# A change to a kernel

A Trainium2 kernel in raw Bass. Each change is traced through the code before it is run; then its result is given, and at the end why.

## The inputs

From the reference program:

~~~python
D_MODEL = 1024
BATCH = 1
SEQ = 512
DEPTH = 2
DEC_BATCH = 8
DEC_SEQ = 1
PAST_LEN = 1024
PAGE_SIZE = 128
HEAD_DIM = 64
N_FOX_HEADS = 8
N_RET_HEADS = 8
FOX_WIDTH = N_FOX_HEADS * HEAD_DIM
RET_WIDTH = N_RET_HEADS * HEAD_DIM
EVEN_IN = 3 * FOX_WIDTH + N_FOX_HEADS + 4 * RET_WIDTH
CONV_WIDTH = 3
D_FF = 2816
Q_BLOCK = 128
RET_CHUNK = 128
RET_ANGLE_BASE = 10000.0
N_EVEN = (DEPTH + 1) // 2
N_ODD = DEPTH // 2
N_MOD = 9
DEEPNORM_ALPHA = (2.0 * DEPTH) ** 0.25
DEEPNORM_BETA = (8.0 * DEPTH) ** -0.25
LN_EPS = 1e-5
GN_EPS = 1e-6
kernel_name = "fox_retnet_shortconv_macaron_deepnorm_adaln_step"
_drawn_inputs = setup_inputs
def setup_inputs(seed: int = 0) -> dict:
    key = jax.random.key(seed)
    k = jax.random.split(key, 24)
    def nrm(kk, shape, scale):
        return jax.random.normal(kk, shape, jnp.float32) * scale
    n_pages = PAST_LEN // PAGE_SIZE
    used = DEC_BATCH * n_pages
    n_phys = used + max(1, used // 4)
    page_table = jax.random.permutation(k[0], n_phys)[:used].reshape(DEC_BATCH, n_pages).astype(jnp.int32)
    d = D_MODEL
    return {
        "x_prompt": nrm(k[1], (BATCH, SEQ, d), 1.0),
        "x_sample": nrm(k[2], (DEC_BATCH, DEC_SEQ, d), 1.0),
        "cache_k": nrm(k[3], (N_EVEN, n_phys, PAGE_SIZE, N_FOX_HEADS, HEAD_DIM), 1.0),
        "cache_v": nrm(k[4], (N_EVEN, n_phys, PAGE_SIZE, N_FOX_HEADS, HEAD_DIM), 1.0),
        "cache_logf": jax.nn.log_sigmoid(3.0 + nrm(k[5], (N_EVEN, n_phys, PAGE_SIZE, N_FOX_HEADS), 1.0)),
        "state_ret": nrm(k[6], (N_EVEN, DEC_BATCH, N_RET_HEADS, HEAD_DIM, HEAD_DIM), 0.5),
        "state_conv": nrm(k[7], (N_ODD, DEC_BATCH, CONV_WIDTH - 1, d), 1.0),
        "page_table": page_table,
        "c_prompt": nrm(k[8], (BATCH, d), 1.0),
        "c_sample": nrm(k[9], (DEC_BATCH, d), 1.0),
        "w_ada": nrm(k[10], (DEPTH, d, N_MOD * d), 0.5 * d ** -0.5),
        "b_ada": nrm(k[11], (DEPTH, N_MOD * d), 0.01),
        "w_ffn_in": nrm(k[12], (DEPTH, 2, d, 2 * D_FF), d ** -0.5),
        "w_ffn_out": nrm(k[13], (DEPTH, 2, D_FF, d), DEEPNORM_BETA * D_FF ** -0.5),
        "ln_g": 1.0 + nrm(k[14], (DEPTH, 3, d), 0.01),
        "ln_b": nrm(k[15], (DEPTH, 3, d), 0.01),
        "w_in_even": nrm(k[16], (N_EVEN, d, EVEN_IN), d ** -0.5),
        "b_forget": 3.0 + nrm(k[17], (N_EVEN, N_FOX_HEADS), 0.5),
        "w_out_even": nrm(k[18], (N_EVEN, d, d), DEEPNORM_BETA * d ** -0.5),
        "w_in_odd": nrm(k[19], (N_ODD, d, 3 * d), d ** -0.5),
        "conv_w": nrm(k[20], (N_ODD, CONV_WIDTH, d), CONV_WIDTH ** -0.5),
        "w_out_odd": nrm(k[21], (N_ODD, d, d), DEEPNORM_BETA * d ** -0.5),
    }
def setup_inputs(seed=0):
    import zlib
    import numpy as np
    out = dict(_drawn_inputs(seed))
    spreads = {}
    factors = {'cache_k': 3.452, 'cache_logf': 23.76}
    for name, (base, spread) in spreads.items():
        noise = np.random.default_rng([zlib.crc32(name.encode()), seed]).standard_normal(out[name].shape)
        drawn = base * np.exp(spread * noise) if base else spread * noise
        out[name] = __import__('jax').numpy.asarray(drawn.astype(out[name].dtype))
    for name, factor in factors.items():
        out[name] = (out[name] * factor).astype(out[name].dtype)
    return out
~~~

## The kernel

This version passes the check below. Parts that the changes do not touch are left out, as marked.

~~~python
import concourse.bass as bass
from concourse import mybir
from contextlib import ExitStack
import numpy as np
D = 1024
KT = D // 128
SEQ = 512
NS = 8
HP, HS = SEQ // 2, NS // 2
HT = HP + HS
NTOK = SEQ + NS
DFF = 2816
FT = DFF // 128
FH = FT // 2
NSUB = 6
MT = 3 * KT
# ... lines 17 to 29 left out
NADA = 3
ADA_W = 256
GROUPS = MT * 128 // ADA_W
GATE_GROUP = 2 * D // ADA_W
PIECES = {2: ((0, 1), (2,), (3, 4), (5,)), 1: ((0, 1, 2), (3, 4, 5))}
FFN = (0, 2, 3, 5)
EVEN, ODD = 1, 4
# ... lines 37 to 44 left out
def host_tables():
# ... lines 46 to 49 left out
    sel = np.zeros((128, 8, 128), f)
    for r in range(8):
        sel[r, r, :] = 1
    delta = np.zeros((128, 8, 8), f)
# ... lines 54 to 57 left out
    for m in range(4):
        gdec[:64, m] = np.exp(lg[2 * m])
        gdec[64:, m] = np.exp(lg[2 * m + 1])
    tail = np.zeros((128, 4, 8), f)
    for j in range(4):
        for h in range(8):
            tail[:, j, h] = np.exp((f(SEQ - 1.0) - (128 * j + p).astype(f)) * lg[h])
    heads = np.zeros((128, 544), f)
    for m in range(4):
        heads[:64, m * 8 + 2 * m] = heads[64:, m * 8 + 2 * m + 1] = 1.0 / HD
        heads[2 * m, 32 + m * 128:32 + m * 128 + 64] = heads[2 * m + 1, 32 + m * 128 + 64:32 + m * 128 + 128] = 1
    bd = np.zeros((128, 128), f)
# ... lines 70 to 79 stand in the diff
    causal = np.where(p[None, :] <= p[:, None], f(0), f(-1e30)).astype(f)
    perm = np.zeros((128, 128), f)
    for d in range(128):
        perm[d, (d + 32) % 64 + 64 * (d // 64)] = 1
    inv = (f(1.0) / (f(10000.0) ** np.linspace(0.0, 1.0, 32, dtype=f))).astype(f)
    pos = np.concatenate([np.arange(SEQ), np.full(NS, NPG * PAGE)]).astype(f)
    ang = (pos[:, None] * inv[None, :]).astype(f).T
    cos = np.tile(np.cos(ang), (4, 1)).astype(f)
    sin = np.concatenate([-np.sin(ang), np.sin(ang)] * 2, axis=0).astype(f)
    even = np.concatenate([tri, strict, causal, perm, cos, sin], axis=1)
    decay = np.zeros((NH, 128, SEQ), f)
# ... lines 91 to 94 left out
def build_step(nc, a, out, last=NSUB):
# ... lines 96 to 103 left out
    with ctx:
        top = [(nc.sbuf_base + 31) // 32 * 32]
        def region(size):
            at = top[0]
# ... lines 108 to 110 left out
        def put(name, shape, dt, at):
            return nc.alloc_sbuf_tensor_at(name, shape, dt, offset=at)
        def new(name, shape, dt=F32):
            size = 4
            for s in shape[1:]:
                size *= s
            return put(name, shape, dt, region(size))
        def sem(name):
            return ctx.enter_context(nc.semaphore(name))
        x = new("x", [128, KT, 2, HT])
        R_H = region(2 * 4 * KT * NTOK)
        h_hi = put("h_hi", [128, KT, 2, HT], F32R, R_H)
        h_lo = put("h_lo", [128, KT, 2, HT], F32R, R_H + 4 * KT * NTOK)
        R_HID = region(2 * 4 * FT * NTOK)
        hid_hi = put("hid_hi", [128, FT, 2, HT], F32R, R_HID)
        hid_lo = put("hid_lo", [128, FT, 2, HT], F32R, R_HID + 4 * FT * NTOK)
        raw = new("raw", [128, 2, FH, 128])
        w_hi = new("w_hi", [128, 2, FH, 128], F32R)
# ... lines 129 to 138 stand in the diff
        p_rows = put("p_rows", [128, 4, 128], F32, R_H + 16384)
        s_rows = put("s_rows", [NS, D], F32, R_H + 16384 + 2048)
        ada_first = put("ada_first", [128, 4, KT, 512], F32, R_HID + 4 * KT * NTOK)
        ada_fifth = put("ada_fifth", [128, KT, 512], F32, R_ADA)
        h32 = put("h32", [128, KT, 2, HT], F32, R_HID)
        y_rows = put("y_rows", [128, 4, D], F32, R_HID)
        ys_rows = put("ys_rows", [NS, D], F32, R_HID + 16384)
# ... lines 146 to 154 left out
        res = new("res", [128, 1710])
        ident, ones, mean_w = res[:, 0:128], res[:, 128:256], res[:, 256:384]
        lane, gdec = res[:, 384:385], res[:, 385:389]
        tail = res[:, 389:421].rearrange("p (j h) -> p j h", j=4)
# ... lines 159 to 170 stand in the diff
        samp_t = new("samp_t", [128, KT, 8])
        eps_ln = new("eps_ln", [128, 1])
        LN_G, LN_B, CONV_W, C_AT = 144, 192, 256, 280
        QF, KF, VF, QR, KR, VR, GR = range(0, 28, 4)
        proj = put("proj", [128, 28, NTOK], F32, R_HID)
        R_TOK = R_HID + 28 * 4 * NTOK
        kf_tok, vf_tok, vr_tok, kr_tok = (put(t, [128, 4, FOXW], F32, R_TOK + 8192 * u)
                                          for u, t in enumerate(("kf_tok", "vf_tok", "vr_tok", "kr_tok")))
# ... lines 179 to 238 left out
        ps = ctx.enter_context(nc.psum_tensor("ps", [128, 8, 512], F32))
# ... lines 240 to 248 left out
        cond_ready = sem("cond_ready")
# ... lines 250 to 255 left out
        ada_full = [sem(f"ada_full{k}") for k in range(NADA)]
        ada_used = sem("ada_used")
# ... lines 258 to 280 left out
        h32_done = sem("h32_done")
        h32_samp = sem("h32_samp")
        samp_mod = sem("samp_mod")
# ... lines 284 to 291 stand in the diff
        y_t = sem("y_t")
        y_copied = sem("y_copied")
        stored = sem("stored")
        named = {}
        def ev(name):
            if name not in named:
                named[name] = sem(name)
            return named[name]
# ... lines 300 to 306 left out
        def store(eng, dst, src):
            eng.dma_start(dst, src).then_inc(stored, 16)
# ... lines 309 to 314 left out
        def is_first(i):
            return isinstance(i, int) and i == 0
# ... lines 317 to 333 left out
        def ada_view(n):
            return w_view(a["w_ada"][n // 3])[:, :, (n % 3) * MT * 128:(n % 3 + 1) * MT * 128]
        def first_ada(g):
            return ada_fifth[:, :, :] if g == 4 else ada_first[:, g % 5]
        def centre(eng, n, part):
            eng.wait_ge(mean_ready, n + 1)
            for t in range(*((0, CENTRE), (CENTRE, KT if n + 1 == last else KT - 1))[part]):
# ... lines 341 to 352 stand in the diff
            pool.wait_ge(mod_steps, mod_steps_before(n) + (5 if n else 2))
            if n == 0:
                pool.wait_ge(x_copied, KT + 1)
# ... lines 356 to 366 left out
        def _(sp):
            def chunk(c, k, src, kt):
                if not (isinstance(c, int) and c < 2):
                    sp.wait_ge(chunk_cut, c - 1)
                sp.dma_start(raw[:, k, 0:kt, :], src).then_inc(raw_full[k], 16)
            def pieces(n, i, pieces_now):
# ... lines 373 to 379 stand in the diff
                                 ).then_inc(ada_full[q % NADA], 16)
            def even_loads(chunk):
                c0 = chunks_before(EVEN)
                for k in range(2):
                    chunk(c0 + k, k, even_in[:, :, k * 128:(k + 1) * 128], KT)
# ... lines 385 to 402 left out
                sp.wait_ge(ada_used, MT * 2)
# ... lines 404 to 453 left out
            sp.dma_start(res[:, :], a["t_res"]).then_inc(consts_in, 16)
# ... lines 455 to 464 left out
            def first(g):
                sp.dma_start(first_ada(g), ada_view(0)[:, :, g * 512:(g + 1) * 512]).then_inc(first_full[g], 16)
# ... lines 467 to 477 left out
            for n in range(last):
# ... lines 479 to 514 left out
                if n == ODD:
                    sp.wait_ge(ev("tail_rows_ready"), 2)
# ... lines 517 to 531 left out
        def _(pool):
            def even_pool():
                pool.wait_ge(chunk_used, chunks_before(EVEN) + 28)
# ... lines 535 to 538 left out
                    pool.wait_ge(ev("later_ready"), NPG - 1 - g)
                    pool.tensor_tensor(later[:, :, g:g + 1], later[:, :, g + 1:g + 2], past[:, :, g + 1:g + 2], ALU.add
                                       ).then_inc(ev("later_ready"), 1)
                pool.wait_ge(ev("tables_in"), 16)
# ... lines 543 to 548 stand in the diff
                pool.wait_ge(hi_cut, c + 1)
                pool.tensor_tensor(w_lo[:, k, 0:kt, :], raw[:, k, 0:kt, :], w_hi[:, k, 0:kt, :].bitcast(F32),
                                   ALU.subtract).then_inc(chunk_cut, 1)
            for n in range(last):
                for second in (False, True):
# ... lines 554 to 558 left out
                    if second:
                        if n == EVEN:
                            for m in range(4):
                                pool.wait_ge(ev("hn_sq_done"), m + 1)
                                pool.wait_ge(ev("gate_silu"), m + 1)
                                pool.tensor_tensor(proj[:, VR + m], proj[:, VR + m], proj[:, GR + m], ALU.mult
                                                   ).then_inc(ev("hn_gated"), 1)
                        per_tile = count // KT
                        def second_body(i):
# ... lines 568 to 575 stand in the diff
                        if n:
                            centre(pool, n - 1, 1)
                        modulate_samples(pool, n)
                        with pool.Fori(1, count // 2) as i:
                            body(i)
                        if n == EVEN:
                            even_pool()
            centre(pool, last - 1, 1)
        @block.tensor
        def _(pe):
            def product(c, k, q, kt, hi, lo, kt0=0, start=True, stop=True, between=None):
                pe.wait_ge(chunk_cut, c + 1)
                for t in range(kt):
                    if between:
                        between(t)
                    for step, (w, v) in enumerate(((w_hi, hi), (w_hi, lo), (w_lo, hi))):
# ... lines 592 to 594 left out
                                           stop=stop and t == kt - 1 and step == 2)
                mm.then_inc(chunk_used, 1)
            def turn_group(n, g):
# ... lines 598 to 618 stand in the diff
                pe.wait_ge(chunk_cut, c + 2)
                for u in range(KT + LAG):
                    for k, t, q in ((0, u, q0), (1, u - LAG, q1)):
# ... lines 622 to 625 left out
                        for step, (w, v) in enumerate(((w_hi, h_hi), (w_hi, h_lo), (w_lo, h_hi))):
# ... lines 627 to 635 left out
            for k, r in ((0, 128), (1, 112), (2, 96), (3, 128)):
                mm = pe.transpose(ps[:, 0, k * 128:k * 128 + r], p_rows[0:r, k, :], ident[0:r, 0:r])
            mm.then_inc(params_t, 1)
# ... lines 639 to 645 stand in the diff
            def first_turned(g):
                pe.wait_ge(rows_copied, g + 1)
                for q in range(4 * g, 4 * g + 4):
                    pe.transpose(ps[:, 6 if g < 4 else 7, q * 9:q * 9 + 9],
                                 ada_rows[:, g % 4, (q % 4) * 128:(q % 4) * 128 + 128], ident[0:9, 0:9]).then_inc(ada_used, 1)
            pe.wait_ge(cond_ready, 1)
# ... lines 652 to 688 left out
            def even_pe():
# ... lines 690 to 695 left out
                pe.wait_ge(mod_steps, mod_steps_before(EVEN + 1))
# ... lines 697 to 801 left out
                def score(h, j):
                    r, m = slice(64 * (h % 2), 64 * (h % 2) + 64), h // 2
                    if j == 0:
                        if h:
                            pe.wait_ge(ev("bias_done"), 4 * h)
                        pe.matmul(ps[:, 6, :], sel[:, h, :], c_heads[:, :], start=True, stop=True).then_inc(ev("c_spread"), 1)
# ... lines 808 to 810 left out
                    if j < 4:
                        pe.matmul(ps[:, u % 2, 0:(j + 1) * 128], proj[r, QF + m, j * 128:(j + 1) * 128],
                                  proj[r, KF + m, 0:(j + 1) * 128], start=True, stop=True).then_inc(ev("scores_done"), 1)
                    else:
                        k = j - 4
                        pe.matmul(ps[:, u % 2, 0:SEQ - k * 128], proj[r, KR + m, k * 128:(k + 1) * 128],
                                  proj[r, QR + m, k * 128:SEQ], start=True, stop=True).then_inc(ev("scores_done"), 1)
# ... lines 818 to 920 left out
            for n in range(last):
                if n in FFN:
# ... lines 923 to 943 left out
                    def body(i):
                        for j in range(2):
                            for k in range(2):
                                if k == 0 and not (n == 0 and is_first(i)):
                                    pe.wait_ge(drained, 2 * (KT * n + i * 2 + j - 1))
                                now = PIECES[2][2 * j + k] if n + 1 < last else ()
# ... lines 950 to 958 left out
                else:
                    if n == EVEN:
                        even_pe()
                        hi, lo = h_hi, h_lo
                    else:
                        odd_pe()
                        hi, lo = mix_hi, mix_lo
                    def body(i):
                        for k in range(2):
                            pe.wait_ge(drained, 2 * (KT * n + i * 2 + k - 1))
                            now = PIECES[1][k] if n + 1 < last else ()
# ... lines 970 to 993 left out
        def _(act):
# ... lines 995 to 1013 left out
            def modulate_act(n):
                m = n % 2
                act.wait_ge(mod_steps, mod_steps_before(n) + (5 if n else 2))
                for t in range(KT):
# ... lines 1018 to 1023 left out
                    act.activation(h_hi[:, t], h32[:, t], ACT.Identity).then_inc(h_hi_done, 1)
            def cut(c, k, kt):
# ... lines 1026 to 1028 left out
                act.activation(w_hi[:, k, 0:kt, :], raw[:, k, 0:kt, :], ACT.Identity).then_inc(hi_cut, 1)
            def even_act():
                c0 = chunks_before(EVEN)
                def body(i, more=True):
                    for k in range(2):
# ... lines 1034 to 1039 left out
                        act.activation(tile[:, 0:SEQ].rearrange("p (h c) -> p h c", h=2), ps[:, 2 * k:2 * k + 2, 0:HP],
                                       ACT.Identity).then_inc(ev("copied"), 1)
                        act.activation(tile[:, SEQ:NTOK].rearrange("p (h c) -> p h c", h=2), ps[:, 2 * k:2 * k + 2, HP:HT],
                                       ACT.Identity).then_inc(ev("copied"), 1)
# ... lines 1044 to 1046 left out
                act.activation(fg_hi[:, :, :], w_fg[:, :, :], ACT.Identity).then_inc(ev("fg_cut"), 1)
# ... lines 1048 to 1052 left out
                act.activation(q_s[:, :], ps[0:NS, 4, :], ACT.Identity).then_inc(ev("q_s_ready"), 1)
# ... lines 1054 to 1058 left out
                for b in range(NS):
                    act.wait_ge(ev("q_spread"), b + 1)
                    act.activation(q_all[:, b, :], ps[:, 4 + 2 * (b % 2), :], ACT.Identity).then_inc(ev("q_spread_copied"), 1)
# ... lines 1062 to 1079 left out
                for m in range(4):
                    act.activation(proj[:, GR + m], proj[:, GR + m], ACT.Silu).then_inc(ev("gate_silu"), 1)
                act.wait_ge(ev("c_made"), 1)
                act.activation(c_cols[:, :, :].rearrange("p j h -> p (j h)"), ps[:, 5, 0:4 * NH], ACT.Identity).then_inc(ev("c_copied"), 1)
                act.activation(c_heads[:, :], ps[0:NH, 6, :], ACT.Identity).then_inc(ev("c_copied"), 1)
                for u, rows in enumerate((k_s, v_s, vr_s)):
                    act.wait_ge(ev("s_rows_t"), u + 1)
                    act.activation(rows[:, :], ps[0:NS, 4 + u, :], ACT.Identity).then_inc(ev("tok_copied"), 1)
                act.wait_ge(ev("ret_state_made"), 1)
                for t in range(2):
                    r = slice(64 * t, 64 * t + 64)
                    act.activation(ret_state[r, :, :], ps[r, 7, :].rearrange("p (m c) -> p m c", m=4)[:, :, 64 * t:64 * t + 64],
                                   ACT.Identity).then_inc(ev("ret_state_ready"), 1)
# ... lines 1093 to 1095 left out
                act.activation(sm["new"][:, :], sm["new"][:, :], ACT.Exp).then_inc(ev("s_exp"), 1)
                act.wait_ge(ev("ret_s_made"), 1)
                for t in range(2):
                    r = slice(64 * t, 64 * t + 64)
                    act.activation(proj[r, VR:VR + 4, SEQ:NTOK], ps[r, t, 256:288].rearrange("p (m b) -> p m b", m=4),
                                   ACT.Identity).then_inc(ev("ret_s_copied"), 1)
# ... lines 1102 to 1133 left out
                for m in range(4):
# ... lines 1135 to 1137 left out
                    act.activation(hn_sq[:, m % 2, :], proj[:, VR + m], ACT.Square).then_inc(ev("hn_sq_done"), 1)
# ... lines 1139 to 1142 left out
                for t in range(KT):
                    if t >= 4:
                        act.wait_ge(ev("hn_scaled"), t - 3)
                    act.activation(h_hi[:, t, :, 0:HP], mixed_tile(t)[:, 0:SEQ].rearrange("p (h c) -> p h c", h=2),
                                   ACT.Identity).then_inc(ev("cat_hi"), 1)
                act.wait_ge(ev("fox_s_done"), 1)
                for u, first in enumerate((VF, VR)):
                    act.activation(h_hi[:, 4 * u:4 * u + 4, :, HP:HT],
                                   proj[:, first:first + 4, SEQ:NTOK].rearrange("p t (h c) -> p t h c", h=2),
                                   ACT.Identity).then_inc(ev("cat_hi"), 1)
                for k in range(2):
                    cut(chunks_before(EVEN, True) + k, k, KT)
            def odd_act():
                c0 = chunks_before(ODD)
                def body(i):
                    for j in range(2):
# ... lines 1159 to 1164 left out
                        act.activation(cg[:, :, :], pair(0), ACT.Identity).then_inc(ev("cg_copied"), 1)
                        cut(c0 + i * 6 + q + 4, q % 2, KT)
                        act.wait_ge(ev("conv_steps"), m * 12 + 11)
                        act.activation(mix_hi[:, bass.ds(m, 1)].rearrange("p a h c -> p (a h) c"), mixed[:, j],
                                       ACT.Identity).then_inc(ev("mixed_hi"), 1)
                body(0)
                affine(ODD - 1)
# ... lines 1172 to 1174 left out
                act.activation(tail_rows[:, 0, :], ps[:, 7, 0:128], ACT.Identity).then_inc(ev("tail_rows_ready"), 1)
                act.activation(tail_rows[0:2 * KT, 1, :], ps[0:2 * KT, 7, 128:256], ACT.Identity).then_inc(ev("tail_rows_ready"), 1)
            def second_product(n):
                c0 = chunks_before(n, True)
# ... lines 1179 to 1204 stand in the diff
                        beyond = static and i * 2 * per_tile + u + 2 >= KT * per_tile
                        chunk = None
                        if not beyond or next_kt:
                            chunk = (c0 + i * 2 * per_tile + u + 2, u % 2, next_kt if beyond else kt)
# ... lines 1209 to 1218 stand in the diff
                            if t == KT // 2:
                                act.wait_ge(half_summed, n + 1)
                                act.activation(shift[:, :, :], pair(2), ACT.Identity, scale=2.0).then_inc(shift_ready, 1)
                            squares(n, SQUARES_WITH[t])
# ... lines 1223 to 1237 stand in the diff
            copy_rows(0)
            copy_rows(1)
            for t in range(KT):
                act.wait_ge(x_t, t + 1)
                act.activation(x[:, t, :, 0:HP], ps[:, 2 + t % 2, :].rearrange("p (h c) -> p h c", h=2),
                               ACT.Identity).then_inc(x_copied, 1)
            act.wait_ge(x_t, KT + 1)
            act.activation(x[:, :, :, HP:HT], ps[:, 4, 0:64].rearrange("p (t h c) -> p t h c", t=KT, h=2),
                           ACT.Identity).then_inc(x_copied, 1)
# ... lines 1247 to 1254 left out
            act.wait_ge(ada_used, MT)
            for n in range(last):
                if n - 1 in (EVEN, ODD):
                    act.wait_ge(*((ev("kv_stored"), 32) if n - 1 == EVEN else (ev("tails_stored"), 32)))
                if n in FFN:
                    f0 = FT * ffns_before(n)
                    def body(i, final):
                        for j in range(2):
# ... lines 1263 to 1267 left out
                            act.activation(silu_a[:, j], pair(2 * j), ACT.Silu).then_inc(silu_done, 1)
                            cut(c + 3, 1, kt)
                            act.wait_ge(gate_done, f0 + i * 2 + j + 1)
                            act.activation(hid_hi[:, bass.ds(i * 2 + j, 1)].rearrange("p a h c -> p (a h) c"), gated[:, j], ACT.Identity).then_inc(hid_hi_done, 1)
# ... lines 1272 to 1284 left out
            for j in range(4):
                for g in range(2):
                    act.wait_ge(y_t, 2 * j + g + 1)
                    act.activation(y_rows[:, j, g * 512:(g + 1) * 512], ps[:, 2 + g, :], ACT.Identity).then_inc(y_copied, 1)
            act.wait_ge(y_t, 9)
            act.activation(ys_rows[:, :].rearrange("p (g c) -> p g c", g=2), ps[0:NS, 4:6, :], ACT.Identity).then_inc(y_copied, 1)
        @block.vector
        def _(dve):
            def modulation(n):
# ... lines 1294 to 1296 left out
                else:
                    dve.wait_ge(ada_used, 2 * KT)
# ... lines 1299 to 1309 left out
            def add_bias(n, q0, q1):
                bias = params[:, n * MT + q0:n * MT + q1].unsqueeze(2).to_broadcast([128, q1 - q0, 9])
                bank, at = (6, 9 * q0) if q0 < 2 * KT else (7, ADA_W if n else 9 * q0)
                dve.tensor_tensor(mod[:, n % 2, q0:q1], ps[:, bank, at:at + 9 * (q1 - q0)].rearrange("p (q c) -> p q c", c=9),
                                  bias, ALU.add).then_inc(mod_steps, 1)
            def gate(n):
                if n:
                    dve.wait_ge(ada_turned, GROUPS * n)
                else:
                    dve.wait_ge(ada_used, MT)
# ... lines 1320 to 1322 left out
                dve.tensor_scalar(v, v, (0.5 if n in FFN else 1.0) / ALPHA, None, ALU.mult).then_inc(mod_steps, 1)
# ... lines 1324 to 1334 left out
            def low(n, t):
                dve.wait_ge(h_hi_done, KT * n + t + 1)
                dve.tensor_tensor(h_lo[:, t], h32[:, t], h_hi[:, t].bitcast(F32), ALU.subtract).then_inc(h_lo_done, 1)
# ... lines 1338 to 1360 left out
            def distance(n, t):
# ... lines 1362 to 1364 left out
                elif t == 2:
                    dve.wait_ge(squared, KT * n + 1)
                dve.tensor_tensor(sq[:, t % 2], x[:, t], shift[:, :, :], ALU.subtract).then_inc(shifted, 1)
# ... lines 1368 to 1370 left out
                        dve.wait_ge(sq_added, a0 + t - 2)
                    dve.tensor_tensor(sq_sum[:, :, :], sq_sum[:, :, :], sq[:, (t - 1) % 2], ALU.add
                                      ).then_inc(sq_added, 1)
# ... lines 1374 to 1381 stand in the diff
                if n:
# ... lines 1383 to 1390 stand in the diff
                    residual(n, t // 2, t % 2, t % 2)
                    if t == KT // 2:
                        dve.wait_ge(shift_ready, n + 1)
# ... lines 1394 to 1396 left out
            def norm(n):
                d0 = 3 * n
                dve.wait_ge(mean_ready, n + 1)
                dve.tensor_tensor(shift[:, :, :], mean[:, :, :], shift[:, :, :], ALU.subtract).then_inc(delta_steps, 1)
# ... lines 1401 to 1404 left out
                dve.tensor_tensor(dev, pair(0), shift[:, :, :], ALU.subtract).then_inc(delta_steps, 1)
# ... lines 1406 to 1412 left out
            def then(name, instruction, count=1):
# ... lines 1414 to 1424 left out
            def even_dve():
                dve.wait_ge(ev("fg_cut"), 1)
                dve.tensor_tensor(fg_lo[:, :, :], w_fg[:, :, :], fg_hi[:, :, :].bitcast(F32), ALU.subtract).then_inc(ev("fg_cut"), 1)
# ... lines 1428 to 1442 left out
                for d, v, w in zip(both(logf), both(lf_a), both(lf_b)):
                    dve.tensor_tensor(d, v, w, ALU.subtract).then_inc(ev("logf_ready"), 1)
                dve.wait_ge(ev("logf_ready"), 2)
                dve.tensor_tensor(sm["col"][0:NS, :].rearrange("p (b h) -> p b h", b=NS),
                                  logf[0:NS, 4:5, :].to_broadcast([NS, NS, NH]), delta, ALU.mult).then_inc(ev("lfnd_ready"), 1)
# ... lines 1448 to 1490 left out
                link(dve.tensor_copy(sm["new"][:, :], ps[:, 5, 0:64]))
# ... lines 1492 to 1495 left out
                dve.tensor_tensor(sm["max"][:, :], sm["max"][:, :], sm["new"][:, :], ALU.max).then_inc(ev("s_reduced"), 1)
# ... lines 1497 to 1510 left out
                dve.tensor_tensor(s_pg, s_pg, wide(ps[:, 5, 64:128]), ALU.subtract).then_inc(ev("s_shifted"), 1)
                dve.tensor_tensor(sm["new"][:, :], sm["new"][:, :], ps[:, 5, 64:128], ALU.subtract).then_inc(ev("s_shifted"), 1)
# ... lines 1513 to 1517 left out
                link(dve.tensor_tensor(sm["new"][:, :], sm["new"][:, :], sm["den"][:, :], ALU.mult))
                link(dve.tensor_tensor(s_pg, s_pg, wide(sm["den"][:, :]), ALU.mult))
                rest()
                dve.tensor_tensor(sm["col"][0:NS, :].rearrange("p (b h) -> p b h", b=NS),
                                  sm["new"][0:NS, :].rearrange("p (b h) -> p b h", b=NS), delta, ALU.mult).then_inc(ev("p_samp"), 1)
# ... lines 1523 to 1555 left out
                for h in range(NH):
# ... lines 1557 to 1559 left out
                    dve.tensor_tensor(own[h].rearrange("p (h d) -> p h d", h=NH),
                                      ps[0:NH, 7, :].rearrange("p (h d) -> p h d", h=NH),
                                      delta[:, :, 0:1].to_broadcast([NH, NH, HD]), ALU.mult).then_inc(ev("own_kept"), 1)
                    if h + 1 < NH:
                        normalise(h + 1)
                    if h % 2:
                        m = h // 2
                        dve.wait_ge(ev("ret_av"), h + 1)
                        dve.tensor_copy(proj[:, VR + m, 0:SEQ], ps[:, 5, :]).then_inc(ev("o_read"), 1)
                        dve.wait_ge(ev("fox_av"), h + 1)
                        dve.tensor_copy(proj[:, VF + m, 0:SEQ], ps[:, 4, :]).then_inc(ev("o_read"), 1)
                for m in range(4):
                    tile = proj[:, VR + m]
                    dve.wait_ge(ev("hn_mean"), m + 1)
                    dve.tensor_tensor(tile.rearrange("p (h c) -> p h c", h=2), tile.rearrange("p (h c) -> p h c", h=2),
                                      pair(m), ALU.subtract).then_inc(ev("hn_centred"), 1)
# ... lines 1576 to 1580 left out
                def low_part(t):
                    dve.wait_ge(ev("cat_hi"), t + 1)
                    dve.tensor_tensor(h_lo[:, t, :, 0:HP], mixed_tile(t)[:, 0:SEQ].rearrange("p (h c) -> p h c", h=2),
                                      h_hi[:, t, :, 0:HP].bitcast(F32), ALU.subtract).then_inc(ev("cat_lo"), 1)
# ... lines 1585 to 1598 left out
                for u, first in enumerate((VF, VR)):
                    dve.wait_ge(ev("cat_hi"), KT + u + 1)
                    dve.tensor_tensor(h_lo[:, 4 * u:4 * u + 4, :, HP:HT],
                                      proj[:, first:first + 4, SEQ:NTOK].rearrange("p t (h c) -> p t h c", h=2),
                                      h_hi[:, 4 * u:4 * u + 4, :, HP:HT].bitcast(F32), ALU.subtract).then_inc(ev("cat_lo"), 1)
            def odd_dve():
# ... lines 1605 to 1609 left out
                def body(i):
                    for j in range(2):
# ... lines 1612 to 1614 left out
                        steps = ev("conv_steps")
                        dve.wait_ge(steps, s0)
                        dve.wait_ge(ev("cg_copied"), m + 1)
                        dve.wait_ge(chunk_used, c0 + i * 6 + 3 * j + 3)
                        dve.tensor_tensor(half2(up[:, 2:2 + SEQ]), cg[:, :, 0:HP], ps[:, 2:4, 0:HP], ALU.mult).then_inc(steps, 1)
                        dve.tensor_tensor(half2(up_s[:, :]), cg[:, :, HP:HT], ps[:, 2:4, HP:HT], ALU.mult).then_inc(steps, 1)
                        dve.wait_ge(steps, s0 + 1)
                        dve.tensor_scalar(z[:, :], up[:, 2:2 + SEQ], w[2], None, ALU.mult).then_inc(steps, 1)
                        dve.wait_ge(steps, s0 + 3)
                        dve.scalar_tensor_tensor(z[:, :], up[:, 1:1 + SEQ], w[1], z[:, :], ALU.mult, ALU.add).then_inc(steps, 1)
                        dve.wait_ge(steps, s0 + 4)
                        dve.scalar_tensor_tensor(z[:, :], up[:, 0:SEQ], w[0], z[:, :], ALU.mult, ALU.add).then_inc(steps, 1)
                        old = [past[:, q, :, bass.ds(m, 1)].rearrange("p b a -> p (b a)") for q in range(2)]
                        dve.tensor_scalar(z_s[:, :], up_s[:, :], w[2], None, ALU.mult).then_inc(steps, 1)
                        dve.wait_ge(steps, s0 + 6)
                        dve.scalar_tensor_tensor(z_s[:, :], old[1], w[1], z_s[:, :], ALU.mult, ALU.add).then_inc(steps, 1)
                        dve.wait_ge(steps, s0 + 7)
                        dve.scalar_tensor_tensor(z_s[:, :], old[0], w[0], z_s[:, :], ALU.mult, ALU.add).then_inc(steps, 1)
                        dve.wait_ge(steps, s0 + 8)
                        if not is_first(i):
                            dve.wait_ge(ev("mixed_hi"), m - 1)
                        dve.tensor_tensor(mixed[:, j, :, 0:HP], half2(z[:, :]), ps[:, 4 + 2 * j:6 + 2 * j, 0:HP], ALU.mult).then_inc(steps, 1)
                        dve.tensor_tensor(mixed[:, j, :, HP:HT], half2(z_s[:, :]), ps[:, 4 + 2 * j:6 + 2 * j, HP:HT], ALU.mult).then_inc(steps, 1)
                        dve.tensor_copy(tail_p[:, :, bass.ds(m, 1)].rearrange("p j a -> p (j a)"), up[:, SEQ:SEQ + 2]).then_inc(steps, 1)
                        dve.tensor_copy(tail_s[:, :, 1, bass.ds(m, 1)].rearrange("p b a -> p (b a)"), up_s[:, :]).then_inc(steps, 1)
                        dve.wait_ge(ev("mixed_hi"), m + 1)
                        t = bass.ds(m, 1)
                        dve.tensor_tensor(mix_lo[:, t].rearrange("p a h c -> p (a h) c"), mixed[:, j],
                                          mix_hi[:, t].rearrange("p a h c -> p (a h) c").bitcast(F32), ALU.subtract
                                          ).then_inc(ev("mixed_lo"), 1)
                loop(dve, True, KT // 2, body)
            dve.wait_ge(params_t, 1)
            for k, r in ((0, 128), (1, 112), (2, 96), (3, 128)):
# ... lines 1648 to 1656 stand in the diff
            for n in range(last):
                if n in FFN:
                    f0 = FT * ffns_before(n)
                    def body(i):
                        for j in range(2):
                            dve.wait_ge(chunk_used, chunks_before(n) + i * 4 + 2 * j + 2)
                            dve.wait_ge(silu_done, f0 + i * 2 + j + 1)
                            if not (n == 0 and is_first(i)):
# ... lines 1665 to 1668 left out
                            dve.tensor_tensor(hid_lo[:, m].rearrange("p a h c -> p (a h) c"), gated[:, j],
                                              hid_hi[:, m].rearrange("p a h c -> p (a h) c").bitcast(F32),
                                              ALU.subtract).then_inc(hid_lo_done, 1)
# ... lines 1672 to 1680 left out
            dve.wait_ge(ln_done, KT * last)
# ... lines 1682 to 1703 left out
~~~

## The check

Each version is built for the chip and then run in the instruction-level simulator with its race detector on. The run must end, and the outputs must be finite and agree with the reference within bounds. A version can fail by a data race, a semaphore race, a deadlock, NaN or inf, wrong values, a read of memory that it has not written, or a refusal by the build. The simulator fills memory that was never written with NaN and refuses most reads of bytes that still belong to an earlier tile.

## Change 1, to the kernel above

~~~diff
--- before.py
+++ after.py
@@ -70,10 +70,11 @@
     bd[:64, :64] = bd[64:, 64:] = 1.0 / HD
     unit = np.zeros((128, 8, 8), f)
     unit[:, np.arange(8), np.arange(8)] = 1
-    two_parts = np.zeros((128, 9), f)
-    two_parts[np.arange(18), np.arange(18) % 9] = 1
+    four_parts = np.zeros((128, 9), f)
+    for r in range(9):
+        four_parts[r::32, r] = 1
     res = np.concatenate([ident, ones, ones / D, p[:, None].astype(f), gdec, tail.reshape(128, 32),
-                          delta.reshape(128, 64), sel.reshape(128, 1024), bd, unit.reshape(128, 64), two_parts], axis=1)
+                          delta.reshape(128, 64), sel.reshape(128, 1024), bd, unit.reshape(128, 64), four_parts], axis=1)
     tri = np.zeros((128, 896), f)
     tri[np.arange(896)[None, :] - 384 >= p[:, None]] = 1
     strict = (p[:, None] > p[None, :]).astype(f)
@@ -129,10 +130,7 @@
         w_lo = new("w_lo", [128, 2, FH, 128], F32R)
         R_ADA = region(4 * 4096)
         ada_w = put("ada_w", [128, NADA, KT // 2, ADA_W], F32, R_ADA)
-        ada_sums = put("ada_sums", [18, ADA_W], F32, R_ADA + NADA * 4096)
-        ada_parts = {place: tuple(put(f"ada_{part}_{name}", [128, NADA, KT // 2, ADA_W], F32R, at + u * NADA * 4096)
-                                  for u, part in enumerate(("hi", "lo")))
-                     for place, name, at in ((False, "h", R_H), (True, "proj", R_HID))}
+        ada_sums = put("ada_sums", [128, ADA_W], F32, R_ADA + NADA * 4096)
         R_TMP = region(5 * 4 * NTOK)
         ada_rows = put("ada_rows", [9, 4, 512], F32, R_TMP)
         x_rows = put("x_rows", [128, 4, D], F32, R_H)
@@ -159,12 +157,11 @@
         delta = res[0:8, 421:485].rearrange("p (b h) -> p b h", b=8)
         sel = res[0:8, 485:1509].rearrange("p (r c) -> p r c", r=8)
         head_mean = res[:, 1509:1637]
-        two_parts = res[0:18, 1701:1710]
+        four_parts = res[:, 1701:1710]
         unit = res[0:8, 1637:1701].rearrange("p (b c) -> p b c", b=8)
         params = new("params", [128, 4 * 128])
         c_t = new("c_t", [128, KT, 9])
-        c_act = new("c_act", [128, KT, 9])
-        c_parts = new("c_parts", [128, KT, 18], F32R)
+        c_act = new("c_act", [128, KT, 32])
         mod = new("mod", [128, 2, MT, 9])
         mod_b = new("mod_b", [128, KT, 9])
         samp8 = new("samp8", [128, 8])
@@ -284,8 +281,7 @@
         samp_out = sem("samp_out")
         rows_made = sem("rows_made")
         rows_copied = sem("rows_copied")
-        ada_hi_cut = sem("ada_hi_cut")
-        ada_cut = sem("ada_cut")
+        c_blank = sem("c_blank")
         ada_turned = sem("ada_turned")
         h_hi_done = sem("h_hi_done")
         h_lo_done = sem("h_lo_done")
@@ -341,12 +337,6 @@
                 centre_tile(eng, t, part)
         def centre_tile(eng, t, part):
             eng.tensor_tensor(x[:, t], x[:, t], mean[:, :, :], ALU.subtract).then_inc(centred[part], 1)
-        def low_pieces(eng, n, i, now):
-            hi, lo = ada_parts[n == EVEN]
-            for q in now:
-                eng.wait_ge(ada_hi_cut, n * MT + i * 6 + q + 1)
-                eng.tensor_tensor(lo[:, q % NADA], ada_w[:, q % NADA], hi[:, q % NADA].bitcast(F32),
-                                  ALU.subtract).then_inc(ada_cut, 1)
         two = lambda v: v.rearrange("p (h c) -> p h c", h=2)
         def modulate_samples(pool, n):
             m = n % 2
@@ -373,7 +363,7 @@
                 for q in pieces_now:
                     c = (n - 1) * MT + i * 6 + q
                     if not (n == 1 and is_first(i) and q < NADA):
-                        sp.wait_ge(ada_cut, c - NADA + 1)
+                        sp.wait_ge(ada_used, MT + c - NADA + 1)
                     half = q % 2 * (KT // 2)
                     sp.dma_start(ada_w[:, q % NADA, :, :],
                                  ada_view(n)[:, half:half + KT // 2, bass.ds(i * 3 * ADA_W + q // 2 * ADA_W, ADA_W)]
@@ -543,6 +533,7 @@
                 for u in range(8):
                     pool.wait_ge(ev("rot_made"), u + 1)
                     pool.tensor_tensor(proj[:, QR + u], proj[:, QR + u], cos_t, ALU.mult).then_inc(ev("rot_cos"), 1)
+            pool.memset(c_act[:, :, :], 0.0).then_inc(c_blank, 1)
             pool.memset(eps_ln[:, :], LN_EPS / ALPHA ** 2).then_inc(eps_ready, 1)
             pool.memset(eps_gn[:, :], GN_EPS).then_inc(eps_ready, 1)
             def cut(c, k, kt):
@@ -568,8 +559,6 @@
                             for u, now in enumerate(PIECES[per_tile]):
                                 c = chunks_before(n, True) + i * 2 * per_tile + u
                                 cut(c, u % 2, kt)
-                                if n in FFN and n + 1 < last:
-                                    low_pieces(pool, n, i, now)
                         loop(pool, False, KT // 2, second_body)
                     else:
                         body(0)
@@ -598,21 +587,18 @@
                 pe.wait_ge(rows_copied, 6 + (n - 1) * GROUPS + g + 1)
                 bank, at = (6, g * 18) if g < GATE_GROUP else (7, ADA_W + (g - GATE_GROUP) * 18)
                 for u in range(2):
-                    mm = pe.matmul(ps[:, bank, at + u * 9:at + u * 9 + 9], ada_sums[:, u * 128:(u + 1) * 128], two_parts,
+                    mm = pe.matmul(ps[:, bank, at + u * 9:at + u * 9 + 9], ada_sums[:, u * 128:(u + 1) * 128], four_parts,
                                    start=True, stop=True)
                 mm.then_inc(ada_turned, 1)
             def pieces(n, i, pieces_now):
-                hi, lo = ada_parts[n - 1 == EVEN]
                 for q in pieces_now:
                     if q % 2 == 0 and not (is_first(i) and q == 0):
                         turn_group(n, i * 3 + (q // 2 - 1))
-                    pe.wait_ge(ada_cut, (n - 1) * MT + i * 6 + q + 1)
+                    pe.wait_ge(ada_full[q % NADA], (n - 1) * MT // NADA * 16 + i * 32 + q // NADA * 16 + 16)
                     for t in range(KT // 2):
                         at = q % 2 * (KT // 2) + t
-                        pe.matmul(ps[0:18, 7, 0:ADA_W], c_parts[:, at, :], hi[:, q % NADA, t, :],
-                                  start=at == 0, stop=False)
-                        mm = pe.matmul(ps[0:9, 7, 0:ADA_W], c_parts[:, at, 0:9], lo[:, q % NADA, t, :],
-                                       start=False, stop=at == KT - 1)
+                        mm = pe.matmul(ps[32 * t:32 * t + 32, 7, 0:ADA_W], c_act[:, at, :], ada_w[:, q % NADA, t, :],
+                                       start=at < KT // 2, stop=at >= KT // 2)
                     mm.then_inc(ada_used, 1)
             def first_products(n, q0, q1):
                 c = chunks_before(n)
@@ -639,7 +625,7 @@
             def first_rows(g, tiles):
                 pe.wait_ge(first_full[g], 16)
                 for t in tiles:
-                    mm = pe.matmul(ps[0:9, (0, 1, 0, 1, 4, 5)[g], :], c_act[:, t, :], first_ada(g)[:, t, :],
+                    mm = pe.matmul(ps[0:9, (0, 1, 0, 1, 4, 5)[g], :], c_act[:, t, 0:9], first_ada(g)[:, t, :],
                                    start=t == 0, stop=t == KT - 1)
                 if t == KT - 1:
                     mm.then_inc(rows_made, 1)
@@ -1179,26 +1165,16 @@
                 per_tile = 2 if n in FFN else 1
                 kt, next_kt = tiles_of_product(n, True), next_tiles(n, True)
                 steps = PIECES[per_tile]
-                hi = ada_parts[n == EVEN][0]
-                def high_piece(i, q):
-                    if not (is_first(i) and q < NADA):
-                        act.wait_ge(ada_used, (n + 1) * MT + i * 6 + q - NADA + 1)
-                    act.wait_ge(ada_full[q % NADA], n * MT // NADA * 16 + i * 32 + q // NADA * 16 + 16)
-                    act.activation(hi[:, q % NADA], ada_w[:, q % NADA], ACT.Identity).then_inc(ada_hi_cut, 1)
                 def group_sums(i, q):
                     act.wait_ge(ada_used, (n + 1) * MT + i * 6 + q + 1)
-                    act.activation(ada_sums[:, :], ps[0:18, 7, 0:ADA_W], ACT.Identity).then_inc(rows_copied, 1)
-                def modulation_parts(i, now, then, chunk=None):
-                    cuts = [((now[-1] if len(now) > 1 else now[-1] + 1) - 0.5, 2, 0)] if chunk else []
-                    for _, what, q in sorted([(q, 0, q) for q in now if q % 2] + [(q - NADA, 1, q) for q in then] + cuts):
-                        if what == 2:
+                    act.activation(ada_sums[:, :], ps[:, 7, 0:ADA_W], ACT.Identity).then_inc(rows_copied, 1)
+                def modulation_sums(i, now, chunk):
+                    cuts = [((now[-1] if len(now) > 1 else now[-1] + 1) - 0.5, 0)] if chunk else []
+                    for q, sums in sorted([(q, 1) for q in now if q % 2] + cuts):
+                        if sums:
+                            group_sums(i, q)
+                        else:
                             cut(*chunk)
-                        elif what == 0:
-                            group_sums(i, q)
-                        elif q < 6:
-                            high_piece(i, q)
-                        else:
-                            high_piece(i + 1, q - 6)
                 def body(i):
                     for u, now in enumerate(steps):
                         static = isinstance(i, int)
@@ -1209,10 +1185,7 @@
                         if n + 1 == last and chunk:
                             cut(*chunk)
                         if n + 1 < last:
-                            then = (steps + (tuple(q + 6 for q in steps[0]),))[u + 1]
-                            if static and i == KT // 2 - 1 and then[0] >= 6:
-                                then = ()
-                            modulation_parts(i, now, then, chunk)
+                            modulation_sums(i, now, chunk)
                         t, tile_ends = 0, (u + 1) % per_tile == 0
                         if static and i >= KT // 4 and tile_ends:
                             t = i * 2 + u // per_tile
@@ -1223,15 +1196,12 @@
                 act.wait_ge(chunk_used, c0)
                 if n == EVEN:
                     act.wait_ge(ev("cat_lo"), 10)
-                if n + 1 < last:
-                    modulation_parts(0, (), steps[0])
                 loop(act, True, KT // 4, body)
                 body(KT // 4)
                 body(KT // 4 + 1)
             act.wait_ge(c_ready, 1)
-            act.activation(c_act[:, :, :], c_t[:, :, :], ACT.Silu).then_inc(cond_ready, 1)
-            act.wait_ge(cond_ready, 1)
-            act.activation(c_parts[:, :, 0:9], c_act[:, :, :], ACT.Identity).then_inc(cond_ready, 1)
+            act.wait_ge(c_blank, 1)
+            act.activation(c_act[:, :, 0:9], c_t[:, :, :], ACT.Silu).then_inc(cond_ready, 1)
             def copy_rows(g):
                 act.wait_ge(rows_made, g + 1)
                 act.activation(ada_rows[:, g % 4, :], ps[0:9, (0, 1, 0, 1, 4, 5)[g], :], ACT.Identity).then_inc(rows_copied, 1)
@@ -1374,8 +1344,6 @@
             def residuals(n, product_done):
                 def body(i):
                     for j in range(2):
-                        if n not in FFN and n + 1 < last:
-                            low_pieces(dve, n, i, PIECES[1][j])
                         product_done(i, j)
                         residual(n, i, j, j)
                 dve.wait_ge(mod_steps, mod_steps_before(n + 1))
@@ -1383,8 +1351,6 @@
                     dve.wait_ge(ln_done, KT * n)
                 loop(dve, True, KT // 4, body)
                 for t in range(KT // 2, KT):
-                    if n not in FFN and n + 1 < last:
-                        low_pieces(dve, n, t // 2, PIECES[1][t % 2])
                     if t == MODULATE_AT and n + 1 < last:
                         modulation(n + 1)
                     product_done(t // 2, t % 2)
@@ -1648,9 +1614,6 @@
                 dve.tensor_copy(params[:, k * 128:k * 128 + r], ps[:, 0, k * 128:k * 128 + r]).then_inc(params_ready, 1)
             dve.wait_ge(params_ready, 4)
             dve.tensor_copy(c_t[:, :, :], params[:, C_AT:C_AT + 72].rearrange("p (b t) -> p t b", b=9)).then_inc(c_ready, 1)
-            dve.wait_ge(cond_ready, 2)
-            dve.tensor_tensor(c_parts[:, :, 9:18], c_act[:, :, :], c_parts[:, :, 0:9].bitcast(F32), ALU.subtract
-                              ).then_inc(cond_ready, 1)
             modulation(0)
             modulate(0)
             gate(0)
~~~

### Trace

1. The hunks in order.
 - Tables: `two_parts` becomes `four_parts`, 128 x 9, still columns 1701:1710 of `res`.
 - Memory: `ada_parts` goes; `ada_sums` grows from 18 to 128 partitions at the same 1024 bytes.
 - `c_act` becomes [128, 8, 32]; `c_parts` goes.
 - Semaphores: `ada_hi_cut` and `ada_cut` go; `c_blank` arrives.
 - `low_pieces` is removed from Pool and DVE.
 - SP: reuse of an `ada_w` slot now waits on `ada_used`.
 - Pool: a memset of `c_act`.
 - PE: `turn_group` contracts over 128 rows; `pieces` waits on `ada_full` and writes four 32-partition strips of bank 7; `first_rows` slices 0:9.
 - ACT: the high cuts go; `group_sums` reads all of bank 7, columns 0:256.
 - ACT and DVE: the `c_parts` computations go.

2. Tables. `four_parts[r::32, r] = 1` sets rows r, r+32, r+64 and r+96. With strip t holding one partial sum per row, the product with `ada_sums` gives the sum of four strips for condition r. Rows 9 to 31 of each strip meet zeros, and are themselves zero if `c_act` columns 9 to 31 are zero. The width 1701 + 9 = 1710 matches `res`.

3. Space. `c_act` takes 8*32*4 = 1024 bytes against 288 + 576 = 864 before, a growth of 160. `ada_sums` ends at 12288 + 1024 = 13312, inside the 16384-byte region. The growth is small and the total cannot be formed.

4. Who writes `c_act`? Pool: `pool.memset(c_act[:, :, :], 0.0).then_inc(c_blank, 1)`, its first instruction after the definitions. ACT waits `c_blank` 1, then writes columns 0:9 and raises `cond_ready`. PE waits `cond_ready` 1. Thus PE is behind both writers. ACT's self-wait on `cond_ready` and DVE's wait for 2 go with the instructions they guarded. Closed by `act.wait_ge(c_blank, 1)`.

5. Are the new matmuls legal and right? The stationary operand is 128 x 32 fp32, the moving one 128 x 256 fp32, the output 32 partitions at 0, 32, 64 or 96. The Trainium skill's TensorE page takes the column tile from the output's start partition at exactly these values. For q even, `at` is 0..3 and start is true; for q odd, `at` is 4..7, start false and stop true. Each strip receives tiles t and 4+t.

6. Can a start clear another strip's bits? The PSUM page gives the zero region as the bank times the quadrants written. Each strip is one quadrant, so the four groups are independent. `turn_group` with start=True clears bank 7 for groups 8 to 11, but in `pieces` it runs only before an even q, when no group is open. The values hold.

7. `ada_used` rises on the t=3 matmul only. MATMULs complete in program order by the skill, so strips 0 to 2 are finished by then. `group_sums` waits for that increment.

8. Counts. `ada_full`: for n=1, i=0, q=0 PE waits 16; q=3 waits 32; i=1, q=0 waits 48; i=3, q=5 waits 96+16+16 = 128. For n=2, i=0, q=0 it waits 144. Each slot receives eight loads per n, which agrees. SP: n=1, i=0, q=3 waits 24+3-3+1 = 25, piece 0 used; i=3, q=5 has c=23 and waits 45, piece 20 used. A slot has one load in flight.

9. Deadlock? For (0,1) ACT cuts at key 0.5, then sums 1. For (3,4) it sums 3, then cuts, so PE's turn before piece 4 does not need the chunk. For (0,1,2) it sums 1, then cuts; for (3,4,5) sums 3, cuts, sums 5. In `pieces`, PE needs the sum only at the next even piece, and each load needs only piece q-3. No cycle appears in printed lines; SP's call order is left out.

10. The waits that went with the removed block. Before, PE's first piece of a sublayer waited `ada_cut`, which followed `ada_hi_cut`, which followed ACT's `high_piece` inside `second_product`. That put PE behind everything ACT issued before it. Now, in the two `pieces` functions, the first piece waits only on `ada_full[0]`, a DMA completion; SP holds that load by `ada_used` alone (for n=1 by nothing). `turn_group` is skipped at i=0, q=0. Which earlier readers of bank 7 lost their order?

11. Sublayer ODD. ACT ends `odd_act` with `act.activation(tail_rows[:, 0, :], ps[:, 7, 0:128], ...)` and `ps[0:2 * KT, 7, 128:256]`. These columns are the ones that PE's pieces 0 and 1 overwrite, `ps[32 * t:32 * t + 32, 7, 0:ADA_W]`. The old chain placed the write after `high_piece`, behind both tail copies on ACT's queue. What remains for PE at i=0, k=0? `pe.wait_ge(drained, 2 * (KT * n - 1))` with n=4 is 62, met by the preceding sublayers. The product's chunk wait concerns cuts, and the odd body cuts ahead: `cut(c0 + i * 6 + q + 4, ...)` runs before the tail. `mixed_lo` follows `mixed_hi`, also before the tail. The first wait on ACT after the tail is `rows_copied` in the turn before q=2, after pieces 0 and 1. `tail_rows_ready` is waited for by SP in the printed lines; whether it precedes these loads, and whether PE waits for it, is left out.

12. The FFN sublayers. ACT reads `pair(2 * j)` for the silu and the gate half of j=1 would be in banks 6 and 7, read by the gating multiply. ACT's last `hid_hi` waits `gate_done`, so the old chain put PE behind that read as well. Now PE's pieces 0 and 1 belong to step k=0, which uses only hidden tiles 0 to 10 of 22. A wait on the whole hidden tensor would close it, but lines 923 to 943 and 950 to 958 are left out. This one stays possible.

13. EVEN: the product consumes `h_lo`, whose `cat_lo` increments follow DVE's centring reads of `pair(m)`, including banks 6 and 7. If pieces follow the product the order survives; the placement is left out.

14. ACT's wider read at `group_sums` against PE: the next even piece follows `turn_group`, which waits `rows_copied`. ACT's rewrite of `ada_sums` waits for a later `ada_used`, after the turn in PE order. Both close.

15. Weighing. Arithmetic, shapes, counts and blanking hold. The weak place is the removed `ada_cut` chain, which also ordered PE's first write to bank 7 after ACT's tail copies (ODD) and possibly after the gate reads (FFN). No printed wait replaces it. An unseen wait in `odd_pe` or the FFN prologue could, which keeps a pass well possible. The forecast is a data race in bank 7, met first where a second product begins its modulation pieces.

Verdict before the run: it fails with a data race (chance of passing: 45 in 100).

### Result

The version failed with a data race.

~~~text
PsumBankConflict: PSUM bank conflict (core 0): PE WRITE(ps) and the earlier Activation READ(ps) both use PSUM bank 7, partitions 0-31, and nothing orders them: the earlier instruction is Activation instruction #825 and engine PE is only synchronized with Activation instructions through #823.
Prior Instruction I-14159 : ACT Activation out=[dt.float32@tail_rows_148_set+128:[[256, 16], [1, 128]]] in=[dt.float32@ps_set+3712:[[4096, 16], [1, 128]], 0, 1, 0] func=ActivationFunctionType.Identity  update:S[tail_rows_ready]++1
Current Instruction I-10532 :  PE Matmult wait:S[ada_full0]>=528 out=[dt.float32@ps_set+3584:[[4096, 32], [1, 256]]] in=[dt.float32@ada_w_57_set:[[3072, 128], [1, 256]], dt.float32@c_act_79_set:[[256, 128], [1, 32]]] start_tensor_calc=True stop_tensor_calc=False tile_size=(128, 32) tile_position=(0, 0) 
~~~

## Trying a fix

Step 11 found this fault. Activation #825 is the second tail copy, bank 7 from column 128; PE knows ACT only through #823, so #824, likely the first, is open too. The write is piece 0 for n=5: 4*24/3*16 + 16 = 528. PE must wait for both copies.

~~~diff
--- before.py
+++ after.py
@@ -949,4 +949,5 @@
                     else:
                         odd_pe()
+                        pe.wait_ge(ev("tail_rows_ready"), 2)
                         hi, lo = mix_hi, mix_lo
                     def body(i):
~~~

Count 2 of tail_rows_ready needs both copies, so every later PE write to bank 7 follows them. The copies need only earlier PE work if, as is likely, odd_pe issues the tail transposes; otherwise the wait deadlocks. No space or count changes. Sublayers 0 to 3 ran before this message, which eases the FFN doubt of step 12, and sublayer 5 has no pieces. A fault hidden later in ODD remains possible. Chance of passing: 88 in 100.

The patched version passed the check.

The pass confirms that holding PE until both tail copies are done closes the race, and that the added wait does not deadlock; the patched version was not run on a chip. It cures the fault and keeps all of the change. Standing after `odd_pe()`, it can also hold product matmuls that touch other banks, an overlap given up. The same wait before piece 0 in `pieces`, for ODD only, is another place.

## Why change 1 failed

The deciding rule is on the Trainium skill's PSUM page: accesses by two engines to one bank and quadrant need a semaphore between them. Before the change `high_piece` stood behind both copies on ACT's in-order queue, and `ada_hi_cut` and then `ada_cut` carried that order to PE; the completion of this load does not, since SP had not waited for the copies when it issued it. On a chip the matmul may overwrite the tail rows before they are copied, and overlapping accesses raise `PSUM_COLLISION` with bad data.

The trace in hindsight. The forecast was right, and steps 10 and 11 decided it. Recounted, the `drained` wait at the start of ODD's product is 2*(8*4 - 1) = 62, which says nothing of the tail copies.

Steps 11 and 15 left open whether an unseen wait, on PE or by way of SP's loads, orders the pair; the message shows that none does. Step 12 rested on left-out lines for the gate read. The patched version adds no wait in the FFN sublayers, and the simulator found no race there. Step 13, on EVEN, also rested on left-out placement, and no race was reported there either. Step 9 left SP's call order open; the pass shows no deadlock.

To carry over. When a change removes an intermediate step between a load and a matmul, list every earlier access by another engine to the matmul's PSUM bank and quadrants, read or write, that the removed step's engine queue had put in order, including those from an unrelated phase of the kernel, and check that another wait still orders each.
